# Layer-1 mix gate modulation vector moved from the PE matmul path to the DVE accumulate path, with a denser DVE schedule across layer 0's FFN and a plain layer-1 input projection

A Trainium2 kernel in raw Bass, reviewed for correctness before it was run.

## The reference

~~~python
import jax, jax.numpy as jnp
from jax import lax
import numpy as np
D_MODEL = 2048
BATCH = 1
SEQ = 128
DEPTH = 2
DEC_BATCH = 1
DEC_SEQ = 128
PAST_LEN = 128
GRID_W = 64
HEAD_DIM = 128
H_A = 6
H_B = 6
KV_B = 2
REP_B = H_B // KV_B
G_C = 4
C_GROUP = 128
W_A = H_A * HEAD_DIM
W_B = H_B * HEAD_DIM
W_C = G_C * C_GROUP
MIX_WIDTH = W_A + W_B + W_C
NA_ROWS = 8
NA_COLS = 16
WIN = 128
BLK = 128
CHUNK = 128
D_FF = -(-8 * D_MODEL // (3 * 256)) * 256
N_MOD = 6
ROPE_BASE = 10000.0
NORM_EPS = 1e-6
ATTN_SCALE = HEAD_DIM ** -0.5
Q_A = 0
K_A = Q_A + W_A
V_A = K_A + W_A
Q_B = V_A + W_A
K_B = Q_B + W_B
V_B = K_B + KV_B * HEAD_DIM
U_C = V_B + KV_B * HEAD_DIM
V_C = U_C + W_C
IN_WIDTH = V_C + W_C
kernel_name = 'hybrid_prefix_diffusion_step'
def rms_norm(x, g):
    x32 = x.astype(jnp.float32)
    y = x32 * lax.rsqrt(jnp.mean(x32 * x32, axis=-1, keepdims=True) + NORM_EPS)
    return (y * g.astype(jnp.float32)).astype(x.dtype)
def layer_norm(x, g, b):
    x32 = x.astype(jnp.float32)
    mu = jnp.mean(x32, axis=-1, keepdims=True)
    xc = x32 - mu
    y = xc * lax.rsqrt(jnp.mean(xc * xc, axis=-1, keepdims=True) + NORM_EPS)
    return (y * g.astype(jnp.float32) + b.astype(jnp.float32)).astype(x.dtype)
def rope_1d(x, pos):
    half = x.shape[-1] // 2
    freqs = ROPE_BASE ** (-jnp.arange(half, dtype=jnp.float32) / half)
    ang = pos.astype(jnp.float32)[:, None] * freqs[None, :]
    cos, sin = jnp.cos(ang), jnp.sin(ang)
    x32 = x.astype(jnp.float32)
    x1, x2 = x32[..., :half], x32[..., half:]
    return jnp.concatenate([x1 * cos - x2 * sin, x1 * sin + x2 * cos], axis=-1).astype(x.dtype)
def axial_rope(x):
    n = x.shape[-2]
    t = jnp.arange(n)
    half = x.shape[-1] // 2
    return jnp.concatenate([rope_1d(x[..., :half], t // GRID_W),
                            rope_1d(x[..., half:], t % GRID_W)], axis=-1)
def modulation(cond, w_mod, b_mod):
    m = jax.nn.silu(cond) @ w_mod + b_mod
    return jnp.split(m[..., None, :], N_MOD, axis=-1)
def split_projection(h, w_in):
    z = h @ w_in
    b, L, _ = z.shape
    def heads(a, nh):
        return a.reshape(b, L, nh, HEAD_DIM).transpose(0, 2, 1, 3)
    q_a = heads(z[..., Q_A:K_A], H_A)
    k_a = heads(z[..., K_A:V_A], H_A)
    v_a = heads(z[..., V_A:Q_B], H_A)
    q_b = z[..., Q_B:K_B].reshape(b, L, KV_B, REP_B, HEAD_DIM).transpose(0, 2, 3, 1, 4)
    k_b = heads(z[..., K_B:V_B], KV_B)
    v_b = heads(z[..., V_B:U_C], KV_B)
    u_c = jax.nn.gelu(z[..., U_C:V_C])
    v_c = jax.nn.gelu(z[..., V_C:IN_WIDTH])
    return q_a, k_a, v_a, q_b, k_b, v_b, u_c, v_c
def merge_heads(o_a, o_b, o_c, w_out):
    b, _, L, _ = o_a.shape
    o_a = o_a.transpose(0, 2, 1, 3).reshape(b, L, W_A)
    o_b = o_b.transpose(0, 3, 1, 2, 4).reshape(b, L, W_B)
    return jnp.concatenate([o_a, o_b, o_c], axis=-1) @ w_out
def context_attention(q, k, v, sink):
    b, g, r, s, d = q.shape
    nq = s // BLK
    qb = jnp.moveaxis(q.reshape(b, g, r, nq, BLK, d), 3, 0)
    def block(qi):
        sc = jnp.einsum('bgrqd,bgkd->bgrqk', qi, k).astype(jnp.float32) * ATTN_SCALE
        if sink is not None:
            sk = jnp.broadcast_to(sink.astype(jnp.float32)[None, :, :, None, None], (b, g, r, BLK, 1))
            sc = jnp.concatenate([sc, sk], axis=-1)
        p = jax.nn.softmax(sc, axis=-1)[..., :s].astype(v.dtype)
        return jnp.einsum('bgrqk,bgkd->bgrqd', p, v)
    out = lax.map(block, qb)
    return jnp.moveaxis(out, 0, 3).reshape(b, g, r, s, d)
def neighbourhood_attention(q, k, v, ck, cv, rpb):
    b, h, n, d = q.shape
    rows = n // GRID_W
    kr = min(NA_ROWS, rows)
    r = jnp.arange(rows)
    row_idx = jnp.clip(r - kr // 2, 0, rows - kr)[:, None] + jnp.arange(kr)[None, :]
    col = jnp.arange(GRID_W)
    c0 = jnp.clip(col - NA_COLS // 2, 0, GRID_W - NA_COLS)
    col_ok = (col[None, :] >= c0[:, None]) & (col[None, :] < c0[:, None] + NA_COLS)
    idx_r = row_idx - r[:, None] + NA_ROWS - 1
    idx_c = jnp.clip(col[None, :] - col[:, None] + NA_COLS - 1, 0, 2 * NA_COLS - 2)
    bias = rpb[:, idx_r[:, None, :, None], idx_c[None, :, None, :]].astype(jnp.float32)
    q5 = q.reshape(b, h, rows, GRID_W, d)
    k_band = k.reshape(b, h, rows, GRID_W, d)[:, :, row_idx]
    v_band = v.reshape(b, h, rows, GRID_W, d)[:, :, row_idx]
    s_loc = jnp.einsum('bhrqd,bhrjkd->bhrqjk', q5, k_band).astype(jnp.float32) * ATTN_SCALE + bias[None]
    s_loc = jnp.where(col_ok[:, None, :], s_loc, -jnp.inf).reshape(b, h, rows, GRID_W, kr * GRID_W)
    s_ctx = jnp.einsum('bhrqd,bhsd->bhrqs', q5, ck).astype(jnp.float32) * ATTN_SCALE
    p = jax.nn.softmax(jnp.concatenate([s_loc, s_ctx], axis=-1), axis=-1).astype(v.dtype)
    p_loc = p[..., :kr * GRID_W].reshape(b, h, rows, GRID_W, kr, GRID_W)
    p_ctx = p[..., kr * GRID_W:]
    out = (jnp.einsum('bhrqjk,bhrjkd->bhrqd', p_loc, v_band)
           + jnp.einsum('bhrqs,bhsd->bhrqd', p_ctx, cv))
    return out.reshape(b, h, n, d)
def window_attention(q, k, v, ck, cv, sink):
    b, g, r, n, d = q.shape
    nb = n // BLK
    span = BLK + 2 * WIN
    pad = ((0, 0), (0, 0), (WIN, WIN), (0, 0))
    kp, vp = jnp.pad(k, pad), jnp.pad(v, pad)
    idx = (jnp.arange(nb) * BLK)[:, None] + jnp.arange(span)[None, :]
    kb, vb = kp[:, :, idx], vp[:, :, idx]
    qb = q.reshape(b, g, r, nb, BLK, d)
    qpos = jnp.arange(n).reshape(nb, BLK)
    kpos = idx - WIN
    ok = ((jnp.abs(qpos[:, :, None] - kpos[:, None, :]) <= WIN)
          & (kpos[:, None, :] >= 0) & (kpos[:, None, :] < n))
    s_loc = jnp.einsum('bgrnqd,bgnkd->bgrnqk', qb, kb).astype(jnp.float32) * ATTN_SCALE
    s_loc = jnp.where(ok, s_loc, -jnp.inf)
    s_ctx = jnp.einsum('bgrnqd,bgsd->bgrnqs', qb, ck).astype(jnp.float32) * ATTN_SCALE
    sk = jnp.broadcast_to(sink.astype(jnp.float32)[None, :, :, None, None, None], (b, g, r, nb, BLK, 1))
    p = jax.nn.softmax(jnp.concatenate([s_loc, s_ctx, sk], axis=-1), axis=-1).astype(v.dtype)
    sc = ck.shape[2]
    out = (jnp.einsum('bgrnqk,bgnkd->bgrnqd', p[..., :span], vb)
           + jnp.einsum('bgrnqs,bgsd->bgrnqd', p[..., span:span + sc], cv))
    return out.reshape(b, g, r, n, d)
def chunk_gmlp(u, v, w_s, b_s, ln_g, ln_b):
    b, L, _ = v.shape
    vn = layer_norm(v, ln_g, ln_b).reshape(b, L // CHUNK, CHUNK, G_C, C_GROUP)
    s = jnp.einsum('gpq,bnqgc->bnpgc', w_s, vn) + b_s.T[None, None, :, :, None]
    return u * s.reshape(b, L, W_C)
def ffn_sublayer(x, shift, scale, gate, g_pre, g_post, w_gate, w_up, w_down):
    h = rms_norm(x, g_pre) * (1 + scale) + shift
    f = (jax.nn.silu(h @ w_gate) * (h @ w_up)) @ w_down
    return x + gate * rms_norm(f, g_post)
def setup_inputs(seed: int = 0) -> dict:
    key = jax.random.key(seed)
    ks = jax.random.split(key, 26)
    def nrm(k, shape, s):
        return jax.random.normal(k, shape, jnp.float32) * s
    D = D_MODEL
    return {
        'x_prompt': nrm(ks[0], (BATCH, SEQ, D), 1.0),
        'x_sample': nrm(ks[1], (DEC_BATCH, DEC_SEQ, D), 1.0),
        'cache_a_k': nrm(ks[2], (DEC_BATCH, DEPTH, H_A, PAST_LEN, HEAD_DIM), 1.0),
        'cache_a_v': nrm(ks[3], (DEC_BATCH, DEPTH, H_A, PAST_LEN, HEAD_DIM), 1.0),
        'cache_b_k': nrm(ks[4], (DEC_BATCH, DEPTH, KV_B, PAST_LEN, HEAD_DIM), 1.0),
        'cache_b_v': nrm(ks[5], (DEC_BATCH, DEPTH, KV_B, PAST_LEN, HEAD_DIM), 1.0),
        'c': nrm(ks[6], (DEC_BATCH, D), 1.0),
        'c_ctx': nrm(ks[7], (D,), 1.0),
        'mod_w': nrm(ks[8], (DEPTH, D, N_MOD * D), 0.5 * D ** -0.5),
        'mod_b': nrm(ks[9], (DEPTH, N_MOD * D), 0.02),
        'norm_mix_pre': 1.0 + nrm(ks[10], (DEPTH, D), 0.05),
        'norm_mix_post': 1.0 + nrm(ks[11], (DEPTH, D), 0.05),
        'norm_ffn_pre': 1.0 + nrm(ks[12], (DEPTH, D), 0.05),
        'norm_ffn_post': 1.0 + nrm(ks[13], (DEPTH, D), 0.05),
        'w_in': nrm(ks[14], (DEPTH, D, IN_WIDTH), D ** -0.5),
        'w_out': nrm(ks[15], (DEPTH, MIX_WIDTH, D), MIX_WIDTH ** -0.5),
        'rpb_a': nrm(ks[16], (DEPTH, H_A, 2 * NA_ROWS - 1, 2 * NA_COLS - 1), 0.3),
        'sink_b': nrm(ks[17], (DEPTH, KV_B, REP_B), 1.0),
        'gmlp_ln_g': 1.0 + nrm(ks[18], (DEPTH, W_C), 0.05),
        'gmlp_ln_b': nrm(ks[19], (DEPTH, W_C), 0.02),
        'gmlp_w': nrm(ks[20], (DEPTH, G_C, CHUNK, CHUNK), CHUNK ** -0.5),
        'gmlp_b': 1.0 + nrm(ks[21], (DEPTH, G_C, CHUNK), 0.1),
        'w_gate': nrm(ks[22], (DEPTH, D, D_FF), D ** -0.5),
        'w_up': nrm(ks[23], (DEPTH, D, D_FF), D ** -0.5),
        'w_down': nrm(ks[24], (DEPTH, D_FF, D), D_FF ** -0.5),
    }
def reference(x_prompt, x_sample, cache_a_k, cache_a_v, cache_b_k, cache_b_v, c, c_ctx,
              mod_w, mod_b, norm_mix_pre, norm_mix_post, norm_ffn_pre, norm_ffn_post,
              w_in, w_out, rpb_a, sink_b, gmlp_ln_g, gmlp_ln_b, gmlp_w, gmlp_b,
              w_gate, w_up, w_down):
    xp = x_prompt
    ka_list, va_list, kb_list, vb_list = [], [], [], []
    for l in range(DEPTH):
        sm, cm, gm, sf, cf, gf = modulation(c_ctx, mod_w[l], mod_b[l])
        h = rms_norm(xp, norm_mix_pre[l]) * (1 + cm) + sm
        q_a, k_a, v_a, q_b, k_b, v_b, u_c, v_c = split_projection(h, w_in[l])
        o_a = context_attention(q_a[:, :, None], k_a, v_a, None)[:, :, 0]
        o_b = context_attention(q_b, k_b, v_b, sink_b[l])
        o_c = chunk_gmlp(u_c, v_c, gmlp_w[l], gmlp_b[l], gmlp_ln_g[l], gmlp_ln_b[l])
        xp = xp + gm * rms_norm(merge_heads(o_a, o_b, o_c, w_out[l]), norm_mix_post[l])
        xp = ffn_sublayer(xp, sf, cf, gf, norm_ffn_pre[l], norm_ffn_post[l], w_gate[l], w_up[l], w_down[l])
        ka_list.append(k_a)
        va_list.append(v_a)
        kb_list.append(k_b)
        vb_list.append(v_b)
    xs = x_sample
    for l in range(DEPTH):
        sm, cm, gm, sf, cf, gf = modulation(c, mod_w[l], mod_b[l])
        h = rms_norm(xs, norm_mix_pre[l]) * (1 + cm) + sm
        q_a, k_a, v_a, q_b, k_b, v_b, u_c, v_c = split_projection(h, w_in[l])
        o_a = neighbourhood_attention(q_a, k_a, v_a, cache_a_k[:, l], cache_a_v[:, l], rpb_a[l])
        o_b = window_attention(axial_rope(q_b), axial_rope(k_b), v_b,
                               cache_b_k[:, l], cache_b_v[:, l], sink_b[l])
        o_c = chunk_gmlp(u_c, v_c, gmlp_w[l], gmlp_b[l], gmlp_ln_g[l], gmlp_ln_b[l])
        xs = xs + gm * rms_norm(merge_heads(o_a, o_b, o_c, w_out[l]), norm_mix_post[l])
        xs = ffn_sublayer(xs, sf, cf, gf, norm_ffn_pre[l], norm_ffn_post[l], w_gate[l], w_up[l], w_down[l])
    new_a_k = jnp.stack(ka_list, axis=1)
    new_a_v = jnp.stack(va_list, axis=1)
    new_b_k = jnp.stack(kb_list, axis=1)
    new_b_v = jnp.stack(vb_list, axis=1)
    return (xp, xs, new_a_k, new_a_v, new_b_k, new_b_v)
_drawn_inputs = setup_inputs
def setup_inputs(seed=0):
    import zlib
    import numpy as np
    out = dict(_drawn_inputs(seed))
    spreads = {}
    factors = {'norm_mix_post': 2.707,
     'norm_ffn_post': 2.92,
     'rpb_a': 5.05,
     'sink_b': 8.0,
     'gmlp_ln_g': 4.256,
     'gmlp_ln_b': 8.0,
     'cache_b_k': 2.89}
    for name, (base, spread) in spreads.items():
        noise = np.random.default_rng([zlib.crc32(name.encode()), seed]).standard_normal(out[name].shape)
        drawn = base * np.exp(spread * noise) if base else spread * noise
        out[name] = __import__('jax').numpy.asarray(drawn.astype(out[name].dtype))
    for name, factor in factors.items():
        out[name] = (out[name] * factor).astype(out[name].dtype)
    return out
~~~

## The kernel before

This version passed the check below.

Parts that the change does not touch are left out, as marked.

~~~python
from contextlib import ExitStack
import numpy as np
import concourse.bass as bass
from concourse import mybir
F32 = mybir.dt.float32
F32R = mybir.dt.float32r
ALU = mybir.AluOpType
ACT = mybir.ActivationFunctionType
AX_X = mybir.AxisListType.X
P = 128
D = 2048
KD = D // P
DEPTH = 2
CH = 512
ND = D // CH
NH = 6
KVB = 2
GC = 4
W_IN = 4608
W_INC = W_IN // CH
Q_A, K_A, V_A, Q_B, K_B, V_B, U_C, V_C = 0, 768, 1536, 2304, 3072, 3328, 3584, 4096
FF = 5632
FFC = FF // CH
GROUPS = [(0, 4), (4, 4), (8, 3)]
NMODC = 6 * D // CH
SCALE = float(P) ** -0.5
EPS = 1e-6
NEG = -1e30
GRID = 64
KB = 2
UNIT = KD // KB
RING = 4
LEFT = 2
LEAD = 4
IN_ONE = {1: range(0, 4), 5: range(4, 8)}
IN_FIRST, IN_SECOND = {3: range(0, 4)}, {3: range(4, 8)}
LOAD_ONE = {0: [0], 1: [1], 2: [2], 3: [3], 4: [4], 5: [5], 6: [6], 7: [7]}
LOAD_FIRST, LOAD_SECOND = ({0: [j], 2: [j + 1], 4: [j + 2], 6: [j + 3]} for j in (0, 4))
MOD_INIT = 2 * ND
MOD_WIN = W_INC // 2
MOD_OUT = ND // 2
MOD_PE = [2, 3, 4, 8, 9, 10]
MOD_DVE = [5, 6, 7, 11]
MPIECES = 2 * KD
FFN_PIECE = [104, 472]
DVE_FIRST = {5: FFN_PIECE[0] + 8, 6: FFN_PIECE[0] + 92, 7: FFN_PIECE[0] + 176, 11: FFN_PIECE[1] + 8}
def dve_piece_at(v, i):
    return DVE_FIRST[v] + 5 * i // 2
def dve_reduce_at(v):
    return dve_piece_at(v, MPIECES - 1)
DVE_PIECES = {dve_piece_at(v, i): (v, i) for v in MOD_DVE for i in range(MPIECES)}
MOD_FETCH = {g - 3: e for g, e in DVE_PIECES.items()}
MOD_REDUCE = {dve_reduce_at(v): v for v in MOD_DVE}
MOD_TAIL = {dve_reduce_at(v) + 2: v for v in MOD_DVE}
MOD_ROW = {dve_reduce_at(v) + 5: v for v in MOD_DVE}
MOD_COLS = {dve_reduce_at(v) + 8: v for v in MOD_DVE}
def dve_op(v, i, s=0):
    return (MOD_DVE.index(v) * MPIECES + i) * 2 + s
def ring_piece(m=None, j=0, v=None, i=0):
    if v is None:
        return m * UNIT + j + MPIECES * sum(d < vector_of(m) for d in MOD_DVE)
    return MOD_INIT * UNIT + MPIECES * (v - 2) + i
def vector_of(m):
    return 0 if m < MOD_INIT else MOD_PE[(m - MOD_INIT) // ND]
GELU_BEFORE = [("turn_ck", 1), ("turn", 1, 1)]
BANKS = ["A0", "A1", "B0", "B1", "M", "X0", "X1", "T"]
def attention_steps():
    def mods(*parts):
        return [(f"mod_{p}",) for p in parts]
    s = mods("first") + [("turn", 0, b) for b in range(5)] + mods("second")
    s += [("score", 0), ("gate",), ("turn_ws",), ("turn_ck", 0), ("turn_ck", 1)] + mods("tail", "first")
    s += [("score", 1)] + [("turn", 1, b) for b in range(3)] + [("soft", 0)] + mods("second")
    s += [("norm_v", 0), ("turn", 1, 3), ("turn", 1, 4), ("value", 0), ("soft", 1)] + mods("tail", "first")
    s += [("score", 2), ("norm_v", 1)] + mods("second") + [("value", 1)] + mods("tail", "first")
    s += [("score", 3), ("soft", 2), ("gate_c", 0), ("gate_c", 1)] + mods("second")
    s += [("value", 2), ("soft", 3), ("turn_c", 0), ("turn_c", 1)] + mods("tail", "first")
    s += [("value", 3)] + mods("second", "tail")
    return s
def mod_ends(m):
# ... lines 80 to 84 left out
QUARTER = 2 * W_INC
# ... lines 86 to 88 left out
START_MOD = {QUARTER * n + r: (2 * n + 2 + i // 2, range(4 * (i % 2), 4 * (i % 2) + 4))
             for n in range(ND - 1) for i, r in enumerate((1, 4, 7, 10))}
START_MOD.update({QUARTER * 2 + 13: (MOD_INIT, range(0, 4)), QUARTER * 2 + 16: (MOD_INIT, range(4, 8))})
START_MOD.update({QUARTER * 3 + r: (MOD_INIT + 1 + i // 2, range(4 * (i % 2), 4 * (i % 2) + 4))
                  for i, r in enumerate((1, 4, 7, 10, 13, 16))})
START_FETCH = {g + 3 + h: (m, js[2 * h:2 * h + 2]) for g, (m, js) in START_MOD.items() for h in range(2)}
def start_chunk(m):
    return (m % 2) * ND + m // 2
def score_banks(n):
    return [range(0, 4), range(4, 6)] if n < 2 else [range(0, 2), range(2, 4), range(4, 6)]
class Plan:
    def __init__(self):
        self.unit, self.mod, self.use = 0, 0, dict.fromkeys(BANKS, 0)
        self.fills, self.fill = dict.fromkeys(BANKS, 0), {}
        self.at = {}
        self.turn_bank = 0
        self.acc_bank = 0
        self.mark(("init",))
        self.take("X0")
        self.mods(MOD_INIT)
        for l in range(DEPTH):
            self.pre(l, 0)
            self.mark((l, "win"))
            self.unit += W_INC
            self.mods(MOD_WIN)
            self.takes(["A0", "A1"], (W_INC + 1) // 2 if l else ND * W_INC // 2)
            self.takes(["B0", "B1"], W_INC // 2 if l else ND * W_INC // 2)
            self.mark((l, "att"))
            self.attention(l)
            self.mark((l, "out"))
            self.unit += ND
            self.takes(["A0", "A1", "B0", "B1"], ND // 2)
            self.mods(MOD_OUT + 1)
            self.pre(l, 1)
            for g, (_, n) in enumerate(GROUPS):
                self.mark((l, "up", g))
                self.unit += 2 * n
                self.takes(["A0", "A1", "B0", "B1", "X0", "X1"], n)
                if g == 1:
                    self.gate(l, 1)
                self.mark((l, "down", g))
                self.unit += n if n < 4 else ND
                self.takes(["A0", "A1", "B0", "B1"], ND // 2)
    def mark(self, key):
        self.at[key] = (self.unit, self.mod, dict(self.use))
    def mods(self, n):
        self.mod += n
        self.takes(["M", "T"], n)
# ... lines 137 to 157 left out
    def attention(self, l):
        uses = []
        for step in attention_steps():
# ... lines 161 to 172 left out
            elif step[0] == "mod_first":
                self.mods(1)
            uses.append((step, banks, mine if step[0] == "mod_first" else mine - 1))
        self.at[(l, "attention")] = uses
def build_program(nc, a):
    plan = Plan()
    TOTAL = plan.unit * UNIT
# ... lines 180 to 183 left out
    with ExitStack() as ctx:
        def sem(name):
            return ctx.enter_context(nc.semaphore(name))
        def sb(name, shape, dt=F32, at=ctx):
            return at.enter_context(nc.sbuf_tensor(name, shape, dt))
        bank = {b: ctx.enter_context(nc.psum_tensor(f"bank_{b}", [P, CH], F32)) for b in BANKS}
# ... lines 190 to 194 left out
        x = sb("x", [P, 2, D])
        xt_hi = sb("xt_hi", [P, KD, 2 * P], F32R)
        with ExitStack() as until_mix:
            gate_ffn = sb("gate_ffn", [P, 2, D], F32, until_mix)
        xt_lo = sb("xt_lo", [P, KD, 2 * P], F32R)
        ffn = ExitStack()
        with ExitStack() as until_ffn:
# ... lines 202 to 257 left out
        PADW = 2 * GRID - 1
        rpb_pad = nc.dram_tensor("rpb_pad", [DEPTH * NH * 3, PADW], F32, kind="Internal").ap()
        rpb_rows = nc.dram_tensor("rpb_rows", [GRID, DEPTH * NH * 3, PADW], F32, kind="Internal").ap()
        gate_rows = nc.dram_tensor("gate_rows", [DEPTH * 2, 2 * KD, P], F32, kind="Internal").ap()
# ... lines 262 to 323 left out
        def z_complete(engine, l):
            for b in ("A0", "A1", "B0", "B1"):
                engine.wait_ge(freed[b], plan.at[(l, "att")][2][b] + 1)
        def vec_count(l, which):
            return 2 * l + which + ND
        N_CONST = 13
        N_ATT = 12
        block = ctx.enter_context(nc.Block())
        @block.sync
        def _(sp):
            def mod_room(q):
                q -= RING
                if q < 0:
                    return
                for v in MOD_DVE:
                    i = q - ring_piece(v=v)
                    if 0 <= i < MPIECES:
                        return sp.wait_ge(acc_step, dve_op(v, i, 1) + 1)
                sp.wait_ge(mod_used, q - MPIECES * sum(ring_piece(v=v) <= q for v in MOD_DVE) + 1)
            def mod_piece(q, lv, k, n):
                src = a["mod_w"][lv, k * P:(k + 1) * P, n:n + KB * CH].rearrange("p (t n) -> p t n", n=CH)
# ... lines 345 to 354 left out
            def chunk(u, w, row0, col, pieces=UNIT, ph=0):
                for j in range(pieces):
                    piece(u, ph + j, w[row0 + j * KB * P:row0 + (j + 1) * KB * P, bass.ds(col, CH)])
            def mod_chunk(m, l, js=range(UNIT), col=None):
                for j in js:
                    q = ring_piece(m, j)
                    if m < MOD_INIT:
# ... lines 362 to 365 left out
                    else:
                        lv, v = divmod(vector_of(m), 6)
                        mod_piece(q, lv, ND * (m % ND) + j // 2, v * D + j % 2 * KB * CH)
            def both(u, w, col, m=0, l=0, behind={}, js=range(UNIT)):
                for j in js:
                    piece(u, j, w[j * KB * P:(j + 1) * KB * P, bass.ds(col, CH)])
                    if j in behind:
                        mod_chunk(m, l, behind[j])
            def first_unit(u, w, col):
                both(u, w, col, js=range(LEAD))
            def both_rest(u, w, col, m, l):
                for j in range(LEAD):
                    mod_chunk(m, l, LOAD_FIRST.get(j, []))
                both(u, w, col, m, l, LOAD_FIRST, range(LEAD, UNIT))
            def start_load(q):
                _, c, j = start_piece(q)
                piece(0, q, a["w_in"][0, j * KB * P:(j + 1) * KB * P, c * CH:(c + 1) * CH])
            for m in range(2):
                mod_chunk(m, 0, range(0, 4), start_chunk(m))
                if m == 0:
                    for q in range(LEAD):
                        start_load(q)
                mod_chunk(m, 0, range(4, 8), start_chunk(m))
            for q in range(LEAD, ND * QUARTER):
                start_load(q)
                if q in START_FETCH:
                    m, js = START_FETCH[q]
                    mod_chunk(m, 0, js, start_chunk(m))
            for q in range(ND * QUARTER, ND * QUARTER + LEAD + 1):
                if q in START_FETCH:
                    m, js = START_FETCH[q]
                    mod_chunk(m, 0, js)
            for l in range(DEPTH):
                if l:
                    u, m, _ = plan.at[(l, "win")]
                    w = a["w_in"][l]
                    both_rest(u, w, 0, m, l)
                    both(u + 1, w, CH, m, l, LOAD_SECOND)
                    for i in range(1, W_INC // 2):
                        both(i * 2 + u, w, i * 2 * CH, i + m, l, LOAD_FIRST)
                        both(i * 2 + (u + 1), w, i * 2 * CH + CH, i + m, l, LOAD_SECOND)
                    both(u + W_INC - 1, w, (W_INC - 1) * CH)
                u, m, _ = plan.at[(l, "out")]
                w = a["w_out"][l]
                first_unit(u, w, 0)
                for step, _, m_att in plan.at[(l, "attention")]:
                    if step[0] == "mod_first":
                        mod_chunk(m_att, l)
                both_rest(u, w, 0, m, l)
                both(u + 1, w, CH, m, l, LOAD_SECOND)
                for i in range(1, ND // 2):
                    both(i * 2 + u, w, i * 2 * CH, i + m, l, LOAD_FIRST)
                    both(i * 2 + (u + 1), w, i * 2 * CH + CH, i + m, l, LOAD_SECOND)
                first_unit(plan.at[(l, "up", 0)][0], a["w_gate"][l], 0)
                mod_chunk(m + MOD_OUT, l)
                for g, (c0, n) in enumerate(GROUPS):
                    u, _, _ = plan.at[(l, "up", g)]
                    both(u, a["w_gate"][l], c0 * CH, js=range(0 if g else LEAD, UNIT))
                    for i in range(0, n - 1):
                        chunk(i * 2 + (u + 1), a["w_up"][l], 0, i * CH + c0 * CH)
                        chunk(i * 2 + (u + 2), a["w_gate"][l], 0, i * CH + (c0 + 1) * CH)
                    chunk(u + 2 * n - 1, a["w_up"][l], 0, (c0 + n - 1) * CH)
                    u, m, _ = plan.at[(l, "down", g)]
# ... lines 429 to 434 left out
                if l + 1 < DEPTH:
                    first_unit(plan.at[(l + 1, "win")][0], a["w_in"][l + 1], 0)
            sp.wait_ge(kv_stored, 16 * 4 * DEPTH)
            for n in range(ND):
# ... lines 439 to 444 left out
        def _(pool):
# ... lines 446 to 487 left out
            for l in range(DEPTH):
                n_rstd += 1
                power(ms[:], rstd[:], ms_ready, n_rstd, rstd_ready)
                pool.wait_ge(xt_ready, xt_count(l, 0))
                pool.wait_ge(w_used, (plan.at[(l, "win")][0] + 4) * UNIT)
                load(ck[:, 0:NH, :], a["cache_a_k"][0, l].rearrange("h k d -> k h d"), att_loaded)
                load(ck[:, NH:, :], a["cache_b_k"][0, l].rearrange("h k d -> k h d"), att_loaded)
# ... lines 495 to 543 left out
        def _(pe):
            def free(b, i):
                pe.wait_ge(freed[b], i + 1)
            def read(b, i):
                pe.wait_ge(freed[b], i + 2)
            def dense(u, pair, i, hi, lo, nk=KD, ph=0, ready=None, m=None, behind={}):
                free(pair + "0", i)
                free(pair + "1", i)
# ... lines 552 to 582 left out
            def start():
# ... lines 584 to 588 left out
                for q in range(ND * QUARTER):
# ... lines 590 to 606 left out
                    if n + 1 < ND and r == 12:
                        mod_tail(2 * n + 3)
                        turn_x(0, 0, n + 1)
                mod_tail(MOD_INIT + ND - 1)
            def mod(m, js=range(UNIT)):
                if m >= MOD_INIT:
                    return mod_quarter(m, js)
                for j in js:
                    mraw_ready(pe, ring_piece(m, j))
                    for kb in range(KB):
# ... lines 617 to 620 left out
                    mm.then_inc(mod_used, 1)
            def mod_quarter(m, js):
                for j in js[::2]:
                    for i in (j, j + 1):
                        mraw_ready(pe, ring_piece(m, i))
                    k = ND * (m % ND) + j // 2
                    for c in range(ND):
                        mm = pe.matmul(bank["M"][32 * c:32 * c + 32, :], cond[:, 2 * k:2 * k + 32],
                                       mraw[:, ring_piece(m, j + c // 2) % RING, c % 2, :], start=(k == 0), stop=(k == KD - 1))
                        if c % 2:
                            mm.then_inc(mod_used, 1)
            def mod_tail(m):
                if not mod_ends(m):
                    return
# ... lines 635 to 655 left out
            def pre(l, which):
                def ready(k):
                    if k in (1, 3):
                        turn_x(l, which, 2 + k // 2)
# ... lines 660 to 662 left out
                turn_x(l, which, 1)
                return ready
            def gates(l, which):
                pe.wait_ge(gate_ready, 2 * l + which + 1)
# ... lines 667 to 670 left out
            def attention(l):
                got = {}
                for step, banks, m in plan.at[(l, "attention")]:
                    kind = step[0]
                    if kind in ("mod_first", "mod_second"):
                        mod(m, range(UNIT // 2) if kind == "mod_first" else range(UNIT // 2, UNIT))
                    elif kind == "mod_tail":
                        mod_tail(m)
                    elif kind == "gate":
                        gates(l, 0)
# ... lines 681 to 735 left out
                        b, i = banks[0]
                        free(b, i)
                        for g in range(GC):
                            mm = pe.matmul(bank[b][:, g * P:(g + 1) * P], wst[:, g, :],
                                           z[:, s, V_C + g * P:V_C + (g + 1) * P], start=True, stop=True)
                        mm.then_inc(filled[b], 1)
                    elif kind == "turn_c":
                        s = step[1]
                        read(*got[("gate_c", s)][0])
                        turn(*banks[0], [z[:, s, U_C + g * P:U_C + (g + 1) * P] for g in range(GC)])
                    if banks:
                        got[step] = banks
                return got
            pe.wait_ge(const_loaded, 16 * N_CONST)
            pe.wait_ge(freed["X0"], 1)
            for t in range(4):
                mm = pe.transpose(bank["X0"][:, t * P:(t + 1) * P], vrows[:, t, :], ident[:])
            mm.then_inc(filled["X0"], 1)
            pe.wait_ge(cond_ready, 1)
            start()
            for l in range(DEPTH):
                u, m, use = plan.at[(l, "win")]
                def pair(i, ready=None):
                    dense(i * 2 + u, "A", i + use["A0"], xt_hi, xt_lo, ready=ready, m=i + m, behind=IN_FIRST)
                    dense(i * 2 + (u + 1), "B", i + use["B0"], xt_hi, xt_lo, m=i + m, behind=IN_SECOND)
                    mod_tail(i + m)
                if l:
                    pair(0, pre(l, 0))
                    for i in range(1, W_INC // 2):
                        pair(i)
                    dense(u + W_INC - 1, "A", use["A0"] + W_INC // 2, xt_hi, xt_lo)
                got = attention(l)
                u, m, use = plan.at[(l, "out")]
                for step, banks in got.items():
                    if step[0] in ("value", "turn_c"):
                        for b, i in banks[-2:]:
                            read(b, i)
                for i in range(0, ND // 2):
                    dense(i * 2 + u, "A", i + use["A0"], xt_hi, xt_lo, m=i + m, behind=IN_FIRST)
                    dense(i * 2 + (u + 1), "B", i + use["B0"], xt_hi, xt_lo, m=i + m, behind=IN_SECOND)
                    mod_tail(i + m)
                mod(m + MOD_OUT)
                mod_tail(m + MOD_OUT)
                ready = pre(l, 1)
                for g, (c0, n) in enumerate(GROUPS):
                    u, _, use = plan.at[(l, "up", g)]
                    def turn_hidden(i):
                        for s in range(2):
                            read(f"B{s}", i + use[f"B{s}"])
                            turn(f"X{s}", i + use[f"X{s}"], [hid[:, s, t * P:(t + 1) * P] for t in range(4)])
                    dense(u, "A", use["A0"], xt_hi, xt_lo, ready=None if g else ready)
                    for i in range(0, n - 1):
                        dense(i * 2 + (u + 1), "B", i + use["B0"], xt_hi, xt_lo)
                        dense(i * 2 + (u + 2), "A", i + (use["A0"] + 1), xt_hi, xt_lo)
                        turn_hidden(i)
                    dense(u + 2 * n - 1, "B", use["B0"] + n - 1, xt_hi, xt_lo)
                    def hidden_first(k):
                        if k == KB:
# ... lines 794 to 802 left out
                    for i in range(ND):
                        p = "AB"[i % 2]
                        dense(u, p, use2[p + "0"] + i // 2, ht_hi, ht_lo, nk=4 * n, ph=2 * n * i,
                              ready=hidden_ready if i else hidden_first)
        def ahead(split, u, ph=0, pieces=UNIT, between=None, leave=0):
            for j in range(pieces - leave):
                split(u, ph + LEAD + j)
                if between and j == pieces - 1 - max(leave, 1):
                    between()
        def left_over(split, u, ph=0, pieces=UNIT, part=None):
            for j in range(LEFT) if part is None else [part]:
                split(u, ph + LEAD + pieces - LEFT + j)
        def past_end(u, ph):
            return isinstance(u, int) and u * UNIT + ph >= TOTAL
        @block.scalar
        def _(act):
            n_sq = [0]
            n_hi = [0]
            def split(u, ph):
# ... lines 822 to 826 left out
                act.copy(whi[:, ph % RING], raw[:, ph % RING]).then_inc(hi_ready, 1)
                if u * UNIT + ph in MOD_ROW:
                    v = MOD_ROW[u * UNIT + ph]
                    act.wait_ge(acc_read, MOD_DVE.index(v) + 1)
                    row(vector_tail(v))
            def fill_of(b, i):
# ... lines 833 to 838 left out
            def high(dst, src):
                n_hi[0] += 1
                act.copy(dst, src).then_inc(hi_x, 1)
            def mod_row(i):
                if not mod_ends(i):
                    return
# ... lines 845 to 850 left out
            def squares(l, which, m=None):
                for n in range(ND):
                    if m and n == ND - 1:
                        mod_row(m)
                    for s in range(2):
                        if l or which:
                            act.wait_ge(x_new, 16 * l - 8 * (1 - which) + 2 * n + s + 1)
                        square(x[:, s, n * CH:(n + 1) * CH], ssx[:, s, n:n + 1])
            def pre_part(l, which, b):
# ... lines 860 to 869 left out
                for s, (bk, i) in enumerate(uses):
                    act.wait_ge(freed[bk], i + 2)
                    high(xt_hi[:, 4 * b:4 * b + 4, s * P:(s + 1) * P], xtmp[:, b % 2, s])
            def pre(l, which, m=None):
                squares(l, which, m)
# ... lines 875 to 877 left out
            def start():
                for m in range(2):
                    mod_row(m)
                act.wait_ge(vec_ready, 1)
                pre_part(0, 0, 0)
                for q in range(ND * QUARTER):
                    n, r = divmod(q, QUARTER)
                    split(0, q + LEAD)
                    if n + 1 < ND and r in (5, 11):
                        mod_row(2 * n + 2 + (r == 11))
                    if n + 1 < ND and r == 13:
                        act.wait_ge(vec_ready, n + 2)
                        pre_part(0, 0, n + 1)
                mod_row(MOD_INIT + ND - 1)
            def attention(l):
                z_complete(act, l)
                for step, banks, m in plan.at[(l, "attention")]:
# ... lines 895 to 898 left out
                    if kind == "mod_second":
                        mod_row(m)
                    elif kind in ("turn", "turn_ck", "turn_ws"):
                        b, i = banks[0]
# ... lines 903 to 923 left out
                    elif kind == "value":
# ... lines 925 to 931 left out
                        for (b, i), heads in zip(banks[-2:], (range(0, 4), range(4, 6))):
                            fill_of(b, i)
                            k = len(heads)
                            k0 = ty * NH + heads[0]
                            high(xt_hi[:, k0:k0 + k, s * P:(s + 1) * P], four(bank[b][:])[:, 0:k, :])
                    elif kind == "turn_c":
                        s = step[1]
                        b, i = banks[0]
                        fill_of(b, i)
                        high(xt_hi[:, 12:16, s * P:(s + 1) * P], four(bank[b][:]))
            def exp_last(n):
                act.activation(esink[:, n, 0:1], nmax[:, n, 0:1], ACT.Copy).then_inc(exp_ready, 1)
            act.wait_ge(freed["X0"], 2)
            act.activation(silu_c[:].rearrange("p c t -> p (c t)"), vcols[:, 3 * P:3 * P + 2 * KD],
                           ACT.Silu).then_inc(silu_ready, 1)
            for j in range(LEAD):
                split(0, j)
            act.wait_ge(x_loaded, 32)
            squares(0, 0)
            start()
            for l in range(DEPTH):
                u, m, _ = plan.at[(l, "win")]
                if l:
                    pre(l, 0)
                    ahead(split, u)
                    ahead(split, u + 1, between=lambda: mod_row(m))
                    for i in range(1, W_INC // 2):
                        ahead(split, i * 2 + u)
                        ahead(split, i * 2 + (u + 1), between=lambda: mod_row(i + m))
                    ahead(split, u + W_INC - 1)
                attention(l)
                u, m, use = plan.at[(l, "out")]
                for i in range(ND):
                    ahead(split, u + i, between=(lambda: mod_row(m + i // 2)) if i % 2 else None,
                          leave=LEFT if i == ND - 1 else 0)
                    act.wait_ge(w_used, (u + i + 1) * UNIT)
                    b = f"{'AB'[i % 2]}0"
                    act.copy(f[:, 0, i * CH:(i + 1) * CH], bank[b][:]).then_inc(freed[b], 1)
                    for s in range(2):
                        b = f"{'AB'[i % 2]}{s}"
                        act.wait_ge(freed[b], use[b] + i // 2 + 2)
                        square(f[:, s, i * CH:(i + 1) * CH], ssq[:, s, i:i + 1])
                left_over(split, u + ND - 1)
                pre(l, 1, m + MOD_OUT)
                for g, (c0, n) in enumerate(GROUPS):
                    u, _, use = plan.at[(l, "up", g)]
                    def silu(u, i, first=False):
                        act.wait_ge(w_used, u * UNIT + UNIT)
                        if not (first and g == 0 and l == 0):
                            act.wait_ge(freed["B1"], i + (use["B1"] + 1))
                        for s in range(2):
                            act.activation(sil[:, s, :], bank[f"A{s}"][:], ACT.Silu).then_inc(freed[f"A{s}"], 1)
                    def hidden_high(i):
                        for s in range(2):
                            act.wait_ge(filled[f"X{s}"], i + (use[f"X{s}"] + 1))
                            act.wait_ge(x_loaded, 32)
                            act.copy(ht_hi[:, bass.ds(i * 4, 4), s * P:(s + 1) * P],
                                     four(bank[f"X{s}"][:])).then_inc(ht_hi_ready, 1)
                    ahead(split, u)
                    silu(u, 0, True)
                    for i in range(0, n - 1):
                        ahead(split, i * 2 + (u + 1))
                        ahead(split, i * 2 + (u + 2))
                        silu(i * 2 + (u + 2), i + 1)
                        hidden_high(i)
                    ahead(split, u + 2 * n - 1)
                    hidden_high(n - 1)
                    u, _, use2 = plan.at[(l, "down", g)]
                    for i in range(ND):
                        if n == 4:
                            ahead(split, u + i)
                            act.wait_ge(w_used, (u + i + 1) * UNIT)
                        else:
                            ahead(split, u, 2 * n * i, 2 * n, leave=LEFT if i == ND - 1 else 0)
                            act.wait_ge(w_used, u * UNIT + 2 * n * (i + 1))
                        for s in range(2):
# ... lines 1008 to 1016 left out
        def _(dve):
# ... lines 1018 to 1023 left out
            def split(u, ph):
# ... lines 1025 to 1031 left out
                g = u * UNIT + ph
                if g in MOD_COLS:
                    vector_cols(MOD_COLS[g])
                if g in DVE_PIECES:
                    accumulate(*DVE_PIECES[g])
            def accumulate(v, i):
# ... lines 1038 to 1040 left out
                w = mraw[:, q % RING].rearrange("p t n -> p (t n)")
                if i == 0 and MOD_DVE.index(v):
                    dve.wait_ge(acc_read, MOD_DVE.index(v))
                for s in range(2):
                    c = cond[:, 2 * k + s:2 * k + s + 1]
# ... lines 1046 to 1052 left out
            def fill_of(b, i):
                dve.wait_ge(filled[b], plan.fill.get((b, i), i + 1) if isinstance(i, int) else i + 1)
            def mod_cols(i, col=None):
                if not mod_ends(i):
                    return
# ... lines 1058 to 1092 left out
            def pre_part(l, which, b):
# ... lines 1094 to 1102 left out
                for s in range(2):
                    t = (slice(None), slice(4 * b, 4 * b + 4), slice(s * P, (s + 1) * P))
                    low(xt_lo[t], xtmp[:, b % 2, s], xt_hi[t], xt_ready)
                if b == 0:
                    normal_chunks(range(ND // 2, ND))
# ... lines 1108 to 1174 left out
            def attention(l):
# ... lines 1176 to 1178 left out
                for step, banks, m in plan.at[(l, "attention")]:
                    kind = step[0]
                    if kind == "mod_tail":
                        mod_cols(m)
                    elif kind == "gate":
                        gates(l, 0)
# ... lines 1185 to 1229 left out
                    elif kind == "value":
# ... lines 1231 to 1237 left out
                        for (b, i), heads in zip(banks[-2:], (range(0, 4), range(4, 6))):
                            k = len(heads)
                            k0 = ty * NH + heads[0]
                            t = (slice(None), slice(k0, k0 + k), slice(s * P, (s + 1) * P))
                            low(xt_lo[t], four(bank[b][:])[:, 0:k, :], xt_hi[t], freed[b])
                    elif kind == "norm_v":
                        s = step[1]
# ... lines 1245 to 1263 left out
                    elif kind == "turn_c":
                        s = step[1]
                        b, i = banks[0]
                        t = (slice(None), slice(12, 16), slice(s * P, (s + 1) * P))
                        low(xt_lo[t], four(bank[b][:]), xt_hi[t], freed[b])
            dve.memset(vrows, 0.0).then_inc(vrows_clear, 1)
            dve.memset(minus_half[:], -0.5)
# ... lines 1271 to 1274 left out
            ins.then_inc(ones_ready, 1)
            for b in BANKS:
                dve.memset(clear[:, BANKS.index(b):BANKS.index(b) + 1], 0.0).then_inc(freed[b], 1)
            fill_of("X0", 0)
            dve.tensor_copy(vcols[:], bank["X0"][:]).then_inc(freed["X0"], 1)
            link(dve.memset(rsel4[:], 0.0))
            dve.wait_ge(const_loaded, 16 * N_CONST)
            for c in range(ND):
                q = slice(32 * c, 32 * c + 32)
                ins = dve.tensor_copy(rsel4[q, 2 * c:2 * c + 2], rsel[q, :])
            ins.then_inc(rsel4_ready, 1)
            dve.wait_ge(silu_ready, 1)
            dve.tensor_copy(cond[:, 0:2 * KD].rearrange("p (t c) -> p t c", c=2),
                            silu_c[:].rearrange("p c t -> p t c")).then_inc(cond_ready, 1)
            for j in range(LEAD):
                split(0, j)
            normalise(0, 0)
            start()
            for l in range(DEPTH):
                if l:
                    pre(l, 0, lambda: left_over(split, u, 2 * n * (ND - 1), 2 * n, 1))
                u, m, use = plan.at[(l, "win")]
                def pair(i):
                    ahead(split, i * 2 + u)
                    read_out(i * 2 + u, i * 2 * CH, "A")
                    ahead(split, i * 2 + (u + 1))
                    read_out(i * 2 + (u + 1), i * 2 * CH + CH, "B")
                    mod_cols(i + m)
                if l:
                    for i in range(W_INC // 2):
                        pair(i)
                    ahead(split, u + W_INC - 1)
                    read_out(u + W_INC - 1, (W_INC - 1) * CH, "A")
                gate_vector(l, 0)
                attention(l)
                u, m, use = plan.at[(l, "out")]
                for i in range(ND):
                    ahead(split, u + i, leave=LEFT if i == ND - 1 else 0)
                    dve.wait_ge(w_used, (u + i + 1) * UNIT)
                    b = f"{'AB'[i % 2]}1"
                    dve.tensor_copy(f[:, 1, i * CH:(i + 1) * CH], bank[b][:]).then_inc(freed[b], 1)
                    if i % 2:
                        mod_cols(m + i // 2)
                    gated(l, 0, i)
                post(l, 0, lambda: left_over(split, u + ND - 1, part=0))
                def last_mod():
                    mod_cols(m + MOD_OUT)
                    norm_vectors(l, 1)
                normalise(l, 1, last_mod)
                pre(l, 1, lambda: left_over(split, u + ND - 1, part=1))
                for g, (c0, n) in enumerate(GROUPS):
                    u, _, use = plan.at[(l, "up", g)]
# ... lines 1327 to 1339 left out
                    first = 2 * (FFC * l + c0)
                    ahead(split, u)
                    for i in range(0, n - 1):
                        ahead(split, i * 2 + (u + 1))
                        multiply(i * 2 + (u + 1), i)
                        ahead(split, i * 2 + (u + 2))
                        hidden_low(i, first)
                    ahead(split, u + 2 * n - 1)
                    multiply(u + 2 * n - 1, n - 1)
                    if g == 1:
# ... lines 1350 to 1354 left out
                    for i in range(ND):
                        if n == 4:
                            ahead(split, u + i)
                            dve.wait_ge(w_used, (u + i + 1) * UNIT)
                        else:
                            ahead(split, u, 2 * n * i, 2 * n, leave=LEFT if i == ND - 1 else 0)
                            if i:
                                gated(l, 1, i - 1)
# ... lines 1363 to 1368 left out
                gated(l, 1, ND - 1)
                post(l, 1, lambda: left_over(split, u, 2 * n * (ND - 1), 2 * n, 0))
                if l + 1 < DEPTH:
                    normalise(l + 1, 0, lambda: norm_vectors(l + 1, 0))
_INS = ['x_prompt', 'x_sample', 'cache_a_k', 'cache_a_v', 'cache_b_k', 'cache_b_v', 'c', 'c_ctx', 'mod_w', 'mod_b',
        'norm_mix_pre', 'norm_mix_post', 'norm_ffn_pre', 'norm_ffn_post', 'w_in', 'w_out', 'rpb_a', 'sink_b',
        'gmlp_ln_g', 'gmlp_ln_b', 'gmlp_w', 'gmlp_b', 'w_gate', 'w_up', 'w_down']
_OUTS = [(1, 128, 2048), (1, 128, 2048), (1, 2, 6, 128, 128), (1, 2, 6, 128, 128), (1, 2, 2, 128, 128), (1, 2, 2, 128, 128)]
# ... lines 1377 to 1396 left out
def kernel(**inputs):
# ... lines 1398 to 1401 left out
    for name, v in [(n, inputs[n]) for n in _INS] + list(constants().items()):
        v = np.ascontiguousarray(v)
        arrays[f"in_{name}"] = v
        args[name] = nc.dram_tensor(f"in_{name}", v.shape, F32, kind="ExternalInput").ap()
    for i, shape in enumerate(_OUTS):
        args[f"out_{i}"] = nc.dram_tensor(f"out_{i}", shape, F32, kind="ExternalOutput").ap()
# ... lines 1408 to 1411 left out
~~~

## The change

The modulation vector for layer 1's mix gate (vector 8) is no longer computed by PE matmuls interleaved with layer 1's `w_in` pass. It joins vectors 5, 6 and 7 on the VectorE accumulate path, which runs behind the weight splits of layer 0's FFN. To fit four vectors in that span, the DVE pieces come every second weight piece instead of every two and a half, start earlier, and have their row and column steps retimed. Layer 1's input projection then streams only its own weights, on all engines.

~~~diff
--- before.py
+++ after.py
@@ -38,23 +38,24 @@
 LOAD_FIRST, LOAD_SECOND = ({0: [j], 2: [j + 1], 4: [j + 2], 6: [j + 3]} for j in (0, 4))
 MOD_INIT = 2 * ND
 MOD_WIN = W_INC // 2
 MOD_OUT = ND // 2
-MOD_PE = [2, 3, 4, 8, 9, 10]
-MOD_DVE = [5, 6, 7, 11]
+MOD_PE = [2, 3, 4, 9, 10]
+MOD_DVE = [5, 6, 7, 8, 11]
 MPIECES = 2 * KD
 FFN_PIECE = [104, 472]
-DVE_FIRST = {5: FFN_PIECE[0] + 8, 6: FFN_PIECE[0] + 92, 7: FFN_PIECE[0] + 176, 11: FFN_PIECE[1] + 8}
+DVE_FIRST = {5: FFN_PIECE[0] + 5, 6: FFN_PIECE[0] + 69, 7: FFN_PIECE[0] + 133, 8: FFN_PIECE[0] + 197,
+             11: FFN_PIECE[1] + 8}
 def dve_piece_at(v, i):
-    return DVE_FIRST[v] + 5 * i // 2
+    return DVE_FIRST[v] + (5 * i // 2 if v == 11 else 2 * i)
 def dve_reduce_at(v):
     return dve_piece_at(v, MPIECES - 1)
 DVE_PIECES = {dve_piece_at(v, i): (v, i) for v in MOD_DVE for i in range(MPIECES)}
 MOD_FETCH = {g - 3: e for g, e in DVE_PIECES.items()}
 MOD_REDUCE = {dve_reduce_at(v): v for v in MOD_DVE}
 MOD_TAIL = {dve_reduce_at(v) + 2: v for v in MOD_DVE}
-MOD_ROW = {dve_reduce_at(v) + 5: v for v in MOD_DVE}
-MOD_COLS = {dve_reduce_at(v) + 8: v for v in MOD_DVE}
+MOD_ROW = {dve_reduce_at(v) + 4: v for v in MOD_DVE}
+MOD_COLS = {dve_reduce_at(v) + 9: v for v in MOD_DVE}
 def dve_op(v, i, s=0):
     return (MOD_DVE.index(v) * MPIECES + i) * 2 + s
 def ring_piece(m=None, j=0, v=None, i=0):
     if v is None:
@@ -109,9 +110,9 @@
         for l in range(DEPTH):
             self.pre(l, 0)
             self.mark((l, "win"))
             self.unit += W_INC
-            self.mods(MOD_WIN)
+            self.mods(0 if l else MOD_WIN)
             self.takes(["A0", "A1"], (W_INC + 1) // 2 if l else ND * W_INC // 2)
             self.takes(["B0", "B1"], W_INC // 2 if l else ND * W_INC // 2)
             self.mark((l, "att"))
             self.attention(l)
@@ -396,16 +397,13 @@
                     m, js = START_FETCH[q]
                     mod_chunk(m, 0, js)
             for l in range(DEPTH):
                 if l:
-                    u, m, _ = plan.at[(l, "win")]
+                    u, _, _ = plan.at[(l, "win")]
                     w = a["w_in"][l]
-                    both_rest(u, w, 0, m, l)
-                    both(u + 1, w, CH, m, l, LOAD_SECOND)
-                    for i in range(1, W_INC // 2):
-                        both(i * 2 + u, w, i * 2 * CH, i + m, l, LOAD_FIRST)
-                        both(i * 2 + (u + 1), w, i * 2 * CH + CH, i + m, l, LOAD_SECOND)
-                    both(u + W_INC - 1, w, (W_INC - 1) * CH)
+                    both(u, w, 0, js=range(LEAD, UNIT))
+                    for i in range(1, W_INC):
+                        both(i + u, w, i * CH)
                 u, m, _ = plan.at[(l, "out")]
                 w = a["w_out"][l]
                 first_unit(u, w, 0)
                 for step, _, m_att in plan.at[(l, "attention")]:
@@ -753,13 +751,12 @@
             mm.then_inc(filled["X0"], 1)
             pe.wait_ge(cond_ready, 1)
             start()
             for l in range(DEPTH):
-                u, m, use = plan.at[(l, "win")]
+                u, _, use = plan.at[(l, "win")]
                 def pair(i, ready=None):
-                    dense(i * 2 + u, "A", i + use["A0"], xt_hi, xt_lo, ready=ready, m=i + m, behind=IN_FIRST)
-                    dense(i * 2 + (u + 1), "B", i + use["B0"], xt_hi, xt_lo, m=i + m, behind=IN_SECOND)
-                    mod_tail(i + m)
+                    dense(i * 2 + u, "A", i + use["A0"], xt_hi, xt_lo, ready=ready)
+                    dense(i * 2 + (u + 1), "B", i + use["B0"], xt_hi, xt_lo)
                 if l:
                     pair(0, pre(l, 0))
                     for i in range(1, W_INC // 2):
                         pair(i)
@@ -949,17 +946,13 @@
             act.wait_ge(x_loaded, 32)
             squares(0, 0)
             start()
             for l in range(DEPTH):
-                u, m, _ = plan.at[(l, "win")]
+                u, _, _ = plan.at[(l, "win")]
                 if l:
                     pre(l, 0)
-                    ahead(split, u)
-                    ahead(split, u + 1, between=lambda: mod_row(m))
-                    for i in range(1, W_INC // 2):
-                        ahead(split, i * 2 + u)
-                        ahead(split, i * 2 + (u + 1), between=lambda: mod_row(i + m))
-                    ahead(split, u + W_INC - 1)
+                    for i in range(W_INC):
+                        ahead(split, i + u)
                 attention(l)
                 u, m, use = plan.at[(l, "out")]
                 for i in range(ND):
                     ahead(split, u + i, between=(lambda: mod_row(m + i // 2)) if i % 2 else None,
@@ -1292,15 +1285,14 @@
             start()
             for l in range(DEPTH):
                 if l:
                     pre(l, 0, lambda: left_over(split, u, 2 * n * (ND - 1), 2 * n, 1))
-                u, m, use = plan.at[(l, "win")]
+                u, _, use = plan.at[(l, "win")]
                 def pair(i):
                     ahead(split, i * 2 + u)
                     read_out(i * 2 + u, i * 2 * CH, "A")
                     ahead(split, i * 2 + (u + 1))
                     read_out(i * 2 + (u + 1), i * 2 * CH + CH, "B")
-                    mod_cols(i + m)
                 if l:
                     for i in range(W_INC // 2):
                         pair(i)
                     ahead(split, u + W_INC - 1)
~~~

## The check

The check is the build for the chip, then a run in the instruction-level simulator with its race detector on. The run must end, and the outputs must be finite and agree with the reference within bounds. The ways it can end:

A. it passes
B. a data race: two accesses to the same memory (SBUF, PSUM or DRAM) that nothing orders, a PSUM bank conflict among them
C. a semaphore race: a wait that different increments can meet, or an increment or clear that is not ordered with a wait and can change what the wait sees
D. deadlock or hang: instructions wait on each other for ever, whether the build finds the cycle, the simulator stops, or the run times out
E. NaN or inf turns up in an output or on the way
F. wrong values: finite, but they differ from the reference by more than the check allows
G. a read of memory that was never written or still holds another tile's data, or an access out of bounds
H. the build refuses the kernel: no space, an operand or instruction that the hardware rules do not allow, or a check of the builder such as low-precision accumulation
I. the chip stops the program with an error

## The review, before the run

**Plan counts.** Layer 0 takes mods 8 to 19: four in win, five in attention, three in out. Layer 1 takes 0 + 5 + 3, which is 20 to 27. The total is 28 = 8 + 5·4, matching `MOD_PE = [2, 3, 4, 9, 10]`. Vector 9 is mods 20–23 and vector 10 is 24–27, so they end in the same steps as before. SP, PE, ACT and DVE all drop the layer-1 win mods, and `self.mods(0 if l else MOD_WIN)` drops them in the plan.

**Ring numbering.** `ring_piece(v=8)` is 64 + 32·6 = 256. Mod 20 starts at 160 + 4·32 = 288. The numbering is contiguous, and `mod_room` subtracts the DVE pieces consistently.

**DVE spans.** Layer 0's FFN covers weight pieces 104 to 367.
- Vector 5 runs at 109–171, vector 6 at 173–235, vector 7 at 237–299, vector 8 at 301–363.
- Row steps fall at 175, 239, 303 and 367. Column steps fall at 180, 244, 308 and 372.
- Vectors 6 and 7 are ready before layer 1's norm. Vector 8's columns come at piece 372, in layer 1's win, before `gate_vector(1, 0)`.

**Accumulator reuse.** Vector 6 starts two pieces after vector 5's reduce. `dve.wait_ge(acc_read, MOD_DVE.index(v))` orders it. PE can reach piece 171 without split 173, so this can only stall.

**SP issue order (least trusted).** `MOD_FETCH = {g - 3: e ...}` places each DVE modulation load in SP's weight stream, three weight pieces before its use. `piece` itself is not shown, but it is the common path for weight loads, so the fetch almost certainly hangs there.
- Vector 5 used to start at 104 + 8 = 112, so its first fetch came at weight piece 109.
- It now starts at 109, so the fetch comes at 106.
- At the end of layer 0's out phase SP runs `first_unit(plan.at[(l, "up", 0)][0], a["w_gate"][l], 0)`, which issues pieces 104–107. Only then does it run `mod_chunk(m + MOD_OUT, l)`.
- Here m is 17, so that chunk is mod 19, ring pieces 152–159. The old fetch at 109 came after it. The new fetch at 106 comes before it.

Vector 5's piece 0 is ring piece 64 + 32·3 = 160. In `mod_room(160)`, q becomes 156. No DVE vector owns 156, since vector 5 starts at 160. The wait is therefore `sp.wait_ge(mod_used, 156 - 0 + 1)`, that is 157.

`mod_used` rises once per modulation piece PE consumes. With mods 0–18 complete it stands at 152. Values 153–157 need PE to run `mod(m + MOD_OUT)` on ring pieces 152–156, and SP loads those only after the fetch it is stuck on.

PE waits in `mraw_ready` for piece 152. SP waits for `mod_used` 157. PE's `mod(m + MOD_OUT)` precedes the FFN's `dense` calls, so nothing else can raise the count. ACT and DVE then stall behind PE.

The smallest safe offset is +7, whose fetch at 108 falls in `both(..., js=range(0 if g else LEAD, UNIT))`. Vector 11 keeps +8 (fetch at 477, after pieces 472–475 and mod 27), so layer 1 is safe.

**Rest of the ring.** At spacing 2, a fetch waits for the DVE piece used eight weight pieces earlier, so steady state flows. Mod 20's first four pieces wait on `acc_step` for vector 8's last pieces, which finish at 363.

**Numerics and shapes.** Vector 8 uses the same accumulation already used for 5, 6, 7 and 11. No tensor shape changes.

**Races.** Nothing before weight piece 106 changes in issue order, so no earlier fault is likely to appear. The hidden bank accounting for DVE tails is a lesser doubt.

Chances: A 5%, B 2%, C 1%, D 89%, E 0.5%, F 1.5%, G 0.5%, H 0.4%, I 0.1%.

Forecast: D

## The result

The version deadlocked.

~~~text
DeadlockException: Deadlock detected!
simulate(): machine quiescent with 16 timeline(s) still parked — deadlock:
  core 0 I-14836: parked on SemWait { wait: SyncWait { sync_type: semaphore, id: 119, ant_name: Some("raw_landed_3"), wait_mode: sem_ge_imm, wait_value: Some(432), wait_reg: None }, receive_overhead_ns: 4 }
  core 0 I-18091: parked on SemWait { wait: SyncWait { sync_type: semaphore, id: 146, ant_name: Some("sq_ready"), wait_mode: sem_ge_imm, wait_value: Some(24), wait_reg: None }, receive_overhead_ns: 7 }
  core 0 I-18093: parked on DeviceAcquire { device: Engine { engine: DVE, component: WAIT_STAGE }, role: OTHER, parts: DeviceParts { mask: 65535, mode: 0 } }
  core 0 I-18095: parked on DeviceAcquire { device: Engine { engine: DVE, component: WAIT_STAGE }, role: OTHER, parts: DeviceParts { mask: 65535, mode: 0 } }
  core 0 I-18097: parked on DeviceAcquire { device: Engine { engine: DVE, component: WAIT_STAGE }, role: OTHER, parts: DeviceParts { mask: 65535, mode: 0 } }
  core 0 I-18099: parked on DeviceAcquire { device: Engine { engine: DVE, component: WAIT_STAGE }, role: OTHER, parts: DeviceParts { mask: 65535, mode: 0 } }
  core 0 I-18100: parked on DeviceAcquire { device: Engine { engine: DVE, component: WAIT_STAGE }, role: OTHER, parts: DeviceParts { mask: 65535, mode: 0 } }
  core 0 I-18102: parked on DeviceAcquire { device: Engine { engine: DVE, component: WAIT_STAGE }, role: OTHER, parts: DeviceParts { mask: 65535, mode: 0 } }
  core 0 I-18103: parked on DeviceAcquire { device: Engine { engine: DVE, component: WAIT_STAGE }, role: OTHER, parts: DeviceParts { mask: 65535, mode: 0 } }
  core 0 I-18104: parked on DeviceAcquire { device: Engine { engine: DVE, component: WAIT_STAGE }, role: OTHER, parts: DeviceParts { mask: 65535, mode: 0 } }
  core 0 I-2376: parked on SemWait { wait: SyncWait { sync_type: semaphore, id: 147, ant_name: Some("ms_ready"), wait_mode: sem_ge_imm, wait_value: Some(3), wait_reg: None }, receive_overhead_ns: 35 }
  core 0 I-2378: parked on DeviceAcquire { device: Engine { engine: Pool, component: WAIT_STAGE }, role: OTHER, parts: DeviceParts { mask: 65535, mode: 0 } }
  core 0 I-4742: parked on SemWait { wait: SyncWait { sync_type: semaphore, id: 120, ant_name: Some("mraw_landed_0"), wait_mode: sem_ge_imm, wait_value: Some(624), wait_reg: None }, receive_overhead_ns: 12 }
  core 0 I-563: parked on SemWait { wait: SyncWait { sync_type: semaphore, id: 124, ant_name: Some("mod_used"), wait_mode: sem_ge_imm, wait_value: Some(157), wait_reg: None }, receive_overhead_ns: 0 }
  Core 0: PE waits for SP, SP waits for PE.
[cut]
~~~

## The repair

A later version passed the same check. Against the failing version:

~~~diff
--- before.py
+++ after.py
@@ -37,29 +37,30 @@
 LOAD_ONE = {0: [0], 1: [1], 2: [2], 3: [3], 4: [4], 5: [5], 6: [6], 7: [7]}
 LOAD_FIRST, LOAD_SECOND = ({0: [j], 2: [j + 1], 4: [j + 2], 6: [j + 3]} for j in (0, 4))
 MOD_INIT = 2 * ND
 MOD_WIN = W_INC // 2
 MOD_OUT = ND // 2
 MOD_PE = [2, 3, 4, 9, 10]
 MOD_DVE = [5, 6, 7, 8, 11]
 MPIECES = 2 * KD
 FFN_PIECE = [104, 472]
-DVE_FIRST = {5: FFN_PIECE[0] + 5, 6: FFN_PIECE[0] + 69, 7: FFN_PIECE[0] + 133, 8: FFN_PIECE[0] + 197,
-             11: FFN_PIECE[1] + 8}
+DVE_SPAN = 252
 def dve_piece_at(v, i):
-    return DVE_FIRST[v] + (5 * i // 2 if v == 11 else 2 * i)
+    if v == 11:
+        return FFN_PIECE[1] + 8 + 5 * i // 2
+    return FFN_PIECE[0] + 7 + DVE_SPAN * (MPIECES * MOD_DVE.index(v) + i) // (4 * MPIECES - 1)
 def dve_reduce_at(v):
     return dve_piece_at(v, MPIECES - 1)
 DVE_PIECES = {dve_piece_at(v, i): (v, i) for v in MOD_DVE for i in range(MPIECES)}
 MOD_FETCH = {g - 3: e for g, e in DVE_PIECES.items()}
 MOD_REDUCE = {dve_reduce_at(v): v for v in MOD_DVE}
 MOD_TAIL = {dve_reduce_at(v) + 2: v for v in MOD_DVE}
-MOD_ROW = {dve_reduce_at(v) + 4: v for v in MOD_DVE}
+MOD_ROW = {dve_reduce_at(v) + 3: v for v in MOD_DVE}
 MOD_COLS = {dve_reduce_at(v) + 9: v for v in MOD_DVE}
 def dve_op(v, i, s=0):
     return (MOD_DVE.index(v) * MPIECES + i) * 2 + s
 def ring_piece(m=None, j=0, v=None, i=0):
     if v is None:
         return m * UNIT + j + MPIECES * sum(d < vector_of(m) for d in MOD_DVE)
     return MOD_INIT * UNIT + MPIECES * (v - 2) + i
 def vector_of(m):
     return 0 if m < MOD_INIT else MOD_PE[(m - MOD_INIT) // ND]
~~~

## Which parts matter

Each of these was run through the same check:

- only the part of the repair at lines 46 to 49 (from `DVE_FIRST = {5: FFN_PIECE[0] + 5, 6: FFN_PIECE[0] + 69, 7: FFN_PIECE[0`) of the failing version: passed the check
- only the part of the repair at lines 56 to 56 (from `MOD_ROW = {dve_reduce_at(v) + 4: v for v in MOD_DVE}`) of the failing version: deadlocked, as before

## Why

**The fault.** Two lines cause it together: `DVE_FIRST = {5: FFN_PIECE[0] + 5, ...` and `MOD_FETCH = {g - 3: e for g, e in DVE_PIECES.items()}`. With `FFN_PIECE = [104, 472]`, vector 5's first DVE piece moves from weight piece 112 to 109. Its fetch in SP's weight stream therefore moves from weight piece 109 to 106.

**SP's order.** At the end of layer 0's output projection the printed code is:

- `first_unit(plan.at[(l, "up", 0)][0], a["w_gate"][l], 0)`, which loads weight pieces 104 to 107;
- then `mod_chunk(m + MOD_OUT, l)`, with m = 17, so chunk 19, ring pieces 152 to 159;
- then the remaining pieces, from 108 on, beginning with `both(..., js=range(0 if g else LEAD, UNIT))`.

The old fetch at 109 fell in the third step. The new fetch at 106 falls in the first, ahead of chunk 19.

**SP's wait.** Vector 5's first piece is ring piece 64 + 32·3 = 160. `mod_room(160)` subtracts `RING`, giving 156. No DVE vector owns 156, so SP waits for `mod_used` to reach 157. That is the printed `mod_used` wait with `wait_value: Some(157)`.

**PE's position.** PE has consumed chunks 0 to 18, so `mod_used` stands at 19·8 = 152. Its next modulation work is `mod(m + MOD_OUT)`, ahead of `pre(l, 1)` and the FFN's `dense` calls. It first waits for ring piece 152, which has slot 0. That is the 39th landing there: 39·16 = 624, the printed `mraw_landed_0` value.

**The cycle.** In SP's order the load of piece 152 comes after SP's wait. In PE's order the increments 153 to 157 come after PE's wait. SP holds what PE waits for and PE holds what SP waits for, as the tool says: "PE waits for SP, SP waits for PE."

**The bystanders.** `raw_landed_3` at 432 is 27 landings, which is weight piece 107. So piece 106 was loaded and 107 never was, which places SP's stop even though the body of `piece` is not printed. By elimination the waiter is ACT, whose `left_over(split, u + ND - 1)` covers pieces 106 and 107 before `pre(l, 1, ...)`. DVE's `sq_ready` wait fits squares that ACT issues after that point, and Pool's `ms_ready` wait fits a value due after DVE's wait. The lines that raise these two are not printed.

**The repair.** The part at lines 46 to 49 passes alone. It starts vector 5 at `FFN_PIECE[0] + 7`, piece 111, so the fetch comes at 108, behind chunk 19 in SP's order. PE can then reach 160 and SP's 157 is met. This cures the order inversion; no wait is weakened or removed.

The same part spreads the 128 pieces of vectors 5 to 8 over 252 weight pieces, so vector 8 still ends at 363. The start offset is what moves the first fetch. With the new span but the old +5, the fetch would still be at 106 (arithmetic, not run). An offset of +6 would fetch at 107, still inside `first_unit` (not run).

The `MOD_ROW` change from +4 to +3 has nothing to do with the deadlock: alone it deadlocks as before, and without it the version passes.

**Not settled.** Whether +7 with the plain `2 * i` spacing would pass was not run. It would end vector 8 at 365, and some lines that use the later offsets are left out.

## On a chip

Yes: SP and PE each follow their own instruction stream, and each waits on a semaphore that only the other's later instructions can raise, so the kernel would hang. This rests on the code's order and on the Trainium skill's "Debugging Trainium Hangs", which lists unsatisfiable semaphore waits as a cause of hangs; nothing was run on a chip.

## The review in hindsight

The review found the fault and chose the right letter. What decided it was turning the new start offset into a position in SP's issue order: "The old fetch at 109 came after it. The new fetch at 106 comes before it." It then worked `mod_room(160)` through to 157 and set that against the 152 pieces PE could have consumed. The tool printed exactly 157, and its `mraw_landed_0` value of 624 is ring piece 152, the one the review named.

The stated +7 limit also agrees with the repair, although the repair that passed changed the spacing too.

One side remark is imprecise: "ACT and DVE then stall behind PE." The `raw_landed_3` value of 432 is weight piece 107, which SP never loaded, so ACT's wait is directly on SP, and on PE only through SP. The printed `left_over(split, u + ND - 1)`, with layer 0's out phase at unit 9, gives pieces 106 and 107 and would have shown this. The forecast did not depend on it.

## What to carry to other kernels

When a prefetch is moved earlier in an engine's in-order stream, write out what that stream issues on either side of the new position, and check that nothing it must still issue is needed to satisfy the prefetch's own wait. For a ring that one stream fills for several consumers, check that the order of issue matches the ring numbering: here the fetch of piece 160 was placed before those of pieces 152 to 159. Check the first item of a new schedule at its boundary with the old one, because steady-state spacing can be sound while the first fetch deadlocks.
